# A change to a kernel

A Trainium2 kernel in raw Bass. Each change is traced through the code before it is run; then its result is given, and at the end why.

## The inputs

From the reference program:

~~~python
D_MODEL = 1024
BATCH = 1
SEQ = 512
DEPTH = 1
HEAD_DIM = 64
DSA_HEADS = 8
DSA_Q_RANK = 256
DSA_KV_RANK = 128
IDX_HEADS = 4
IDX_DIM = 64
DSA_TOPK_MAX = 256
MOBA_HEADS = 8
MOBA_BLOCK = 256
MOBA_TOPK = 3
D_FF = 2816
N_MOD = 9
DSA_Q_CHUNK = 128
MOBA_Q_CHUNK = 16
EPS = 1e-6
DSA_WIDTH = DSA_HEADS * HEAD_DIM
MOBA_WIDTH = MOBA_HEADS * HEAD_DIM
IN_SPLITS = (DSA_Q_RANK, DSA_KV_RANK, IDX_DIM, IDX_HEADS, MOBA_WIDTH, MOBA_WIDTH, MOBA_WIDTH, D_MODEL, D_MODEL)
IN_WIDTH = DSA_Q_RANK + DSA_KV_RANK + IDX_DIM + IDX_HEADS + 3 * MOBA_WIDTH + 2 * D_MODEL
kernel_name = "hybrid_dsa_moba_macaron_adaln"
_drawn_inputs = setup_inputs
def setup_inputs(seed: int = 0) -> dict:
    key = jax.random.key(seed)
    ks = jax.random.split(key, 32)
    def nrm(k, shape, scale):
        return jax.random.normal(k, shape, jnp.float32) * scale
    def gain(k, shape):
        return 1.0 + 0.02 * jax.random.normal(k, shape, jnp.float32)
    L = DEPTH
    return {
        "x": nrm(ks[0], (BATCH, SEQ, D_MODEL), 1.0),
        "c": nrm(ks[1], (BATCH, D_MODEL), 1.0),
        "w_ada": nrm(ks[2], (L, D_MODEL, N_MOD * D_MODEL), 0.1 * D_MODEL ** -0.5),
        "b_ada": nrm(ks[3], (L, N_MOD * D_MODEL), 0.01),
        "g_ffn1": gain(ks[4], (L, D_MODEL)),
        "w1_ffn1": nrm(ks[5], (L, D_MODEL, D_FF), D_MODEL ** -0.5),
        "w3_ffn1": nrm(ks[6], (L, D_MODEL, D_FF), D_MODEL ** -0.5),
        "w2_ffn1": nrm(ks[7], (L, D_FF, D_MODEL), D_FF ** -0.5),
        "g_mix": gain(ks[8], (L, D_MODEL)),
        "w_in": nrm(ks[9], (L, D_MODEL, IN_WIDTH), D_MODEL ** -0.5),
        "g_cq": gain(ks[10], (L, DSA_Q_RANK)),
        "g_ckv": gain(ks[11], (L, DSA_KV_RANK)),
        "g_kidx": gain(ks[12], (L, IDX_DIM)),
        "b_kidx": nrm(ks[13], (L, IDX_DIM), 0.01),
        "w_uq": nrm(ks[14], (L, DSA_Q_RANK, DSA_HEADS, HEAD_DIM), DSA_Q_RANK ** -0.5),
        "w_qidx": nrm(ks[15], (L, DSA_Q_RANK, IDX_HEADS, IDX_DIM), DSA_Q_RANK ** -0.5),
        "w_uk": nrm(ks[16], (L, DSA_KV_RANK, DSA_HEADS, HEAD_DIM), DSA_KV_RANK ** -0.5),
        "w_uv": nrm(ks[17], (L, DSA_KV_RANK, DSA_HEADS, HEAD_DIM), DSA_KV_RANK ** -0.5),
        "w_proj_dsa": nrm(ks[18], (L, DSA_WIDTH, D_MODEL), DSA_WIDTH ** -0.5),
        "w_proj_moba": nrm(ks[19], (L, MOBA_WIDTH, D_MODEL), MOBA_WIDTH ** -0.5),
        "w_out": nrm(ks[20], (L, D_MODEL, D_MODEL), D_MODEL ** -0.5),
        "g_ffn2": gain(ks[21], (L, D_MODEL)),
        "w1_ffn2": nrm(ks[22], (L, D_MODEL, D_FF), D_MODEL ** -0.5),
        "w3_ffn2": nrm(ks[23], (L, D_MODEL, D_FF), D_MODEL ** -0.5),
        "w2_ffn2": nrm(ks[24], (L, D_FF, D_MODEL), D_FF ** -0.5),
        "g_final": gain(ks[25], (D_MODEL,)),
    }
def setup_inputs(seed=0):
    import zlib
    import numpy as np
    out = dict(_drawn_inputs(seed))
    spreads = {}
    factors = {'g_ffn1': 2.668, 'g_ckv': 8.0, 'b_kidx': 2.989, 'g_ffn2': 7.078, 'g_final': 2.799}
    for name, (base, spread) in spreads.items():
        noise = np.random.default_rng([zlib.crc32(name.encode()), seed]).standard_normal(out[name].shape)
        drawn = base * np.exp(spread * noise) if base else spread * noise
        out[name] = __import__('jax').numpy.asarray(drawn.astype(out[name].dtype))
    for name, factor in factors.items():
        out[name] = (out[name] * factor).astype(out[name].dtype)
    return out
~~~

## The kernel

This version passes the check below. Parts that the changes do not touch are left out, as marked.

~~~python
from contextlib import ExitStack
import concourse.bass as bass
from concourse import mybir
F32 = mybir.dt.float32
F32R = mybir.dt.float32r
ALU = mybir.AluOpType
ACT = mybir.ActivationFunctionType
AX = mybir.AxisListType
P = 128
SEQ = 512
D_MODEL = 1024
D_FF = 2816
HEADS = 8
HEAD_DIM = 64
IDX_HEADS = 4
TOPK = 128
EPS = 1e-6
KD = D_MODEL // P
KF = D_FF // P
KH = KF // 2
QT = SEQ // P
HP = HEADS // 2
N_MOD = 9
RAW = 4
SPL = 2
U_UP = [0, 108]
U_DOWN = [44, 152]
U_LAT = 60
U_QKV = 64
U_GATE = 76
U_MERGE = 92
U_OUT = 100
QKV_COL = 452
R_BADA, R_G1, R_GM, R_G2, R_GF, R_CQ, R_CKV, R_C, R_GK, R_BK = 0, 72, 80, 88, 96, 104, 106, 107, 115, 116
N_ROWS = 117
ADA_FIRST = 2 * KD
ADA_GROUPS = 4
N_ADA = N_MOD * KD - ADA_FIRST
MASKED = -1.0e30
FUTURE = -3.0e38
TAKEN = -3.3e38
def build_layer(nc, x_in, c_in, w_ada, b_ada, g_ffn1, w1_ffn1, w3_ffn1, w2_ffn1, g_mix, w_in, g_cq, g_ckv,
# ... lines 43 to 45 left out
    with ctx:
        base = -(-nc.sbuf_base // 64) * 64
        def at(name, shape, offset, dt=F32):
            return nc.alloc_sbuf_tensor_at(name, [P] + shape, dt, offset=base + offset)
# ... lines 50 to 55 left out
        big = 94208
# ... lines 57 to 72 left out
        mq = at("mq", [HP, SEQ], big + 38912)
        mk = at("mk", [HP, SEQ], big + 47104)
        mv = at("mv", [QT, SEQ], big + 55296)
        mvT = at("mvT", [HP, SEQ], big + 92160)
        lat_sq = at("lat_sq", [3, SEQ], big + 63488)
        relu = at("relu", [3, SEQ], big + 63488)
        prob = [at(f"prob{i}", [SEQ], big + (63488, 65536, 67584, 110592)[i]) for i in range(4)]
        probT = at("probT", [2, SEQ], big + 69632)
        kw = at("kw", [QT, 68], big + 71680)
        max8 = at("max8", [3, 8], big + 73728)
        gate = [at(f"gate{g}", [SEQ], big + (75776 + 2048 * g if g < KD else 38912 + 2048 * (g - KD))) for g in range(2 * KD)]
        o_hi = [at(f"o_hi{p}", [SEQ], big + (92160 + 2048 * p if p < HP else 55296 + 2048 * (p - HP)), F32R)
                for p in range(2 * HP)]
        o_lo = [at(f"o_lo{p}", [SEQ], big + (100352 + 2048 * p if p < HP else (24576, 26624, 28672, 108544)[p - HP]), F32R)
                for p in range(2 * HP)]
        cq = at("cq", [2, SEQ], big + 75776)
        ckv = at("ckv", [SEQ], big + 79872)
        kiw = at("kiw", [SEQ], big + 81920)
        s_uq = at("s_uq", [2, SEQ], big + 83968)
# ... lines 92 to 99 left out
        msc = big + 114688
        ident = at("ident", [P], msc)
# ... lines 102 to 106 left out
        c_act = at("c_act", [KD], msc + 2880)
        a_mul = at("a_mul", [3, KD], msc + 2944)
        o_mul = at("o_mul", [3, KD], msc + 3072)
        stats = at("stats", [QT, 6], msc + 3200)
        mean = at("mean", [QT, 2], msc + 3328)
        k_rstd = at("k_rstd", [QT, 2], msc + 3392)
        widx = at("widx", [QT, IDX_HEADS], msc + 3456)
        nmax = at("nmax", [4, 1], msc + 3520)
        psumq = at("psumq", [4, 1], msc + 3552)
        rsum = at("rsum", [4, 1], msc + 3584)
        eps = at("eps", [1], msc + 3616)
        warm = at("warm", [1], msc + 3648)
        rtok = at("rtok", [QT], msc + 3680)
        tsum = at("tsum", [QT], msc + 3744)
        lat_rt = at("lat_rt", [2, QT], msc + 3712)
        ps = ctx.enter_context(nc.psum_tensor("ps", [P, 8, SEQ], F32))
        B_SUM, B_MOD = 4, 5
        def sem(name):
            return ctx.enter_context(nc.semaphore(name))
        x_in_sem = [sem(f"x_in{t}") for t in range(QT)]
        x_even = sem("x_even")
        s_rows = sem("s_rows")
        raw_in = [sem(f"raw_in{r}") for r in range(RAW)]
        hi_done = sem("hi_done")
        lo_done = sem("lo_done")
        unit_done = sem("unit_done")
# ... lines 133 to 166 left out
        evac = sem("evac")
# ... lines 168 to 181 left out
        vt_done = sem("vt_done")
        causal_done = sem("causal_done")
        dist_done = sem("dist_done")
        tk_step = sem("tk_step")
        s_psum = sem("s_psum")
        s_used = sem("s_used")
        m_done = sem("m_done")
        e_done = sem("e_done")
        r_done = sem("r_done")
        p_done = sem("p_done")
        pt_psum = sem("pt_psum")
        pt_done = sem("pt_done")
        pv_done = sem("pv_done")
        ohi_done = sem("ohi_done")
        olo_done = sem("olo_done")
        sg_done = sem("sg_done")
        mg_free = sem("mg_free")
        mg_y = sem("mg_y")
        yhi_done = sem("yhi_done")
        ylo_done = sem("ylo_done")
        fin_done = sem("fin_done")
        fin_psum = sem("fin_psum")
        fin_tok = sem("fin_tok")
# ... lines 205 to 207 left out
        def ktiles(w):
            return w.rearrange("(k p) n -> p k n", p=P)
# ... lines 210 to 214 left out
        def nk_of(u):
            return KH if U_DOWN[0] <= u < U_LAT or u >= U_DOWN[1] else KD
        N_UNITS = U_DOWN[1] + 2 * KD
        def done(u):
            return u + 1 + SPL
        def split(u):
            return u + 1 + RAW
        def load_unit(sp, u, j, first, second, nk):
            sp.wait_ge(lo_done, u + 1)
            dst = raw[j][:, 0:nk * P].rearrange("p (k n) -> p k n", k=nk)
            m = first.shape[1]
            sp.dma_start(dst[:, 0:m], first).then_inc(raw_in[j], 16)
            sp.dma_start(dst[:, m:nk], second).then_inc(raw_in[j], 16)
        def load_cols(sp, u, j, w, col, k0, nk):
            m = nk // 2
            load_unit(sp, u, j, w[:, k0:k0 + m, bass.ds(col, P)], w[:, k0 + m:k0 + nk, bass.ds(col, P)], nk)
        def arrivals(u4):
            return 32 * (u4 + 1)
        def split_hi(act, u4, j, nk):
            act.wait_ge(raw_in[j], arrivals(u4))
            act.wait_ge(unit_done, 4 * u4 + j + 1)
            nc.scalar.activation(w_hi[j % SPL][:, 0:nk * P], raw[j][:, 0:nk * P], ACT.Copy).then_inc(hi_done, 1)
        def split_lo(dve, u4, j, nk):
            dve.wait_ge(hi_done, 4 * u4 + j + 1)
            nc.vector.tensor_tensor(w_lo[j % SPL][:, 0:nk * P], raw[j][:, 0:nk * P],
                                    w_hi[j % SPL][:, 0:nk * P].bitcast(F32), ALU.subtract).then_inc(lo_done, 1)
        def hi_u(act, u):
            if u < N_UNITS:
                split_hi(act, u // 4, u % 4, nk_of(u))
        def lo_u(dve, u):
            if u < N_UNITS:
                split_lo(dve, u // 4, u % 4, nk_of(u))
        def mm3(bank, j, kk, rhs_hi, rhs_lo, start, stop):
            hi = w_hi[j % SPL][:, kk * P:(kk + 1) * P]
            lo = w_lo[j % SPL][:, kk * P:(kk + 1) * P]
            nc.tensor.matmul(ps[:, bank, :], hi, rhs_hi, start=start, stop=False)
            nc.tensor.matmul(ps[:, bank, :], hi, rhs_lo, start=False, stop=False)
            return nc.tensor.matmul(ps[:, bank, :], lo, rhs_hi, start=False, stop=stop)
        def unit(bank, j, rhs_hi, rhs_lo, nk=KD, k0=0, start=True, stop=True):
            for kk in range(nk):
                last = mm3(bank, j, kk, rhs_hi[:, k0 + kk, :], rhs_lo[:, k0 + kk, :],
                           start and kk == 0, stop and kk == nk - 1)
            return last
        def act_square(act, n, k):
            act.wait_ge(x_done, KD * n + k + 1)
            if k >= 2:
                act.wait_ge(acc_done, 6 * (n - 1) + k - 1)
            nc.scalar.activation(tmp[:, k % 2, :], xT[:, k, :], ACT.Square).then_inc(sq_done, 1)
        def dve_square_sum(dve, n, k):
            if not 1 <= k < KD - 1:
                return
            dve.wait_ge(sq_done, KD * (n - 1) + k + 1)
            if k > 1:
                dve.wait_ge(acc_done, 6 * (n - 1) + k - 1)
            nc.vector.tensor_tensor(tmp[:, 2, :], tmp[:, 2 if k > 1 else 0, :], tmp[:, k % 2, :], ALU.add)\
                .then_inc(acc_done, 1)
        def pe_keep_busy(count):
            for _ in range(count):
                nc.tensor.matmul(ps[:, 7, 0:P], ident[:, :], ones[:, :], start=True, stop=True)
        def pe_token_sums(pe, n):
            pe.wait_ge(acc_done, 6 * n)
            pe.wait_ge(sq_done, KD * n)
            for t in range(QT):
                nc.tensor.matmul(ps[:, B_SUM, t:t + 1], tmp[:, 2, t * P:(t + 1) * P], ones[:, 0:1], start=True, stop=False)
                last = nc.tensor.matmul(ps[:, B_SUM, t:t + 1], tmp[:, (KD - 1) % 2, t * P:(t + 1) * P], ones[:, 0:1],
                                        start=False, stop=True)
            last.then_inc(sum_done, 1)
        def pe_sum(pe, n):
            if n:
                pe_keep_busy(8)
                pe_token_sums(pe, n)
                pe_keep_busy(6)
            pe.wait_ge(diag_done, n + 1)
            nc.tensor.matmul(ps[:, B_SUM, :], ones[:, :], tmp[:, 3, :], start=True, stop=True).then_inc(row_done, 1)
            if n:
                pe_keep_busy(10)
        def act_warm(act, func):
            act.wait_ge(const_done, 2)
            nc.scalar.activation(warm[:, :], eps[:, :], func)
        def act_sqrt(act, n):
            if n:
                act.wait_ge(sum_done, n)
            else:
                act.wait_ge(tok_sum, QT)
            nc.scalar.activation(rtok[:, :], ps[:, B_SUM, 0:QT] if n else tsum[:, :], ACT.Sqrt, bias=eps[:, :], scale=1.0 / D_MODEL)\
                .then_inc(sqrt_done, 1)
        def dve_diag(dve, dst, r, done_sem, count):
            nc.vector.reciprocal(r, r).then_inc(rstd_done, 1)
            dve.wait_ge(rstd_done, count)
            nc.vector.tensor_tensor(dst.rearrange("p (t n) -> p t n", t=QT), ident[:, :].unsqueeze(1).broadcast_to([P, QT, P]),
                                    r.unsqueeze(2).broadcast_to([P, QT, P]), ALU.mult).then_inc(done_sem, 1)
        def dve_rstd(dve, n):
            dve.wait_ge(sqrt_done, n + 1)
            dve_diag(dve, tmp[:, 3, :], rtok[:, :], diag_done, n + 1 + (2 if n > 1 else 0))
            dve.wait_ge(row_done, n + 1)
        def dve_scaled(n, k):
            nc.vector.scalar_tensor_tensor(nrm[:, k % 4, :], ps[:, B_SUM, :], a_mul[:, n, k:k + 1], xT[:, k, :],
                                           ALU.mult, ALU.mult).then_inc(u_done, 1)
        def dve_low(dve, n, k):
            dve.wait_ge(hhi_done, KD * n + k + 1)
            nc.vector.scalar_tensor_tensor(h_lo[:, k, :], nrm[:, k % 4, :], mods[:, 24 * n + k:24 * n + k + 1],
                                           h_hi[:, k, :].bitcast(F32), ALU.add, ALU.subtract).then_inc(hlo_done, 1)
        def dve_h(dve, n):
            dve_rstd(dve, n)
            dve_scaled(n, 0)
            for k in range(1, KD):
                dve_scaled(n, k)
                dve_low(dve, n, k - 1)
            dve_low(dve, n, KD - 1)
        def act_h(act, n):
            act_sqrt(act, n)
            for k in range(KD):
                act.wait_ge(u_done, KD * n + k + 1)
                nc.scalar.activation(h_hi[:, k, :], nrm[:, k % 4, :], ACT.Identity,
                                     bias=mods[:, 24 * n + k:24 * n + k + 1]).then_inc(hhi_done, 1)
            if n == 2:
                act_warm(act, ACT.Silu)
        def load_rows(eng, vectors):
            for r, src in vectors:
                v = src[0].rearrange("(r n) -> r n", n=P)
                eng.dma_start(rows[r:r + v.shape[0], :], v).then_inc(s_rows, 16)
        def sp_ffn(sp, f, first):
            with sp.Fori(first, KF // 2) as i:
                for j in range(4):
                    load_cols(sp, U_UP[f] + 4 * i + j, j, w_up[f][j % 2], i * (2 * P) + (j // 2) * P, 0, KD)
            with sp.Fori(0, KD // 2) as i:
                for j in range(4):
                    load_cols(sp, U_DOWN[f] + 4 * i + j, j, w_dn[f], i * (2 * P) + (j // 2) * P, (j % 2) * KH, KH)
        def pe_ada(pe, n, slot):
            pe.wait_ge(ada_sum, n + 1)
            nc.tensor.matmul(ps[:, B_MOD, bass.ds(n + ADA_FIRST, 1)], ada_acc[:, slot, :], ones[:, 0:1],
                             start=True, stop=True).then_inc(ada_used, 1)
        def pe_first_pair(pe, u, ready, at_, bank=0):
            lag = 5
            pe.wait_ge(lo_done, split(u))
            for kk in range(KD + lag):
                for q, k in ((0, kk), (1, kk - lag)):
                    if q == 0 and k < KD:
                        pe.wait_ge(ready, at_ + k + 1)
                    if q == 1 and k == 0:
                        pe.wait_ge(lo_done, split(u + 1))
                    if 0 <= k < KD:
                        last = mm3(bank + q, u + q, k, h_hi[:, k, :], h_lo[:, k, :], k == 0, k == KD - 1)
                        if k == KD - 1:
                            last.then_inc(unit_done, 1)
        def pe_ffn(pe, f):
            def up(i, j):
                pe.wait_ge(lo_done, U_UP[f] + 4 * i + j + 1 + RAW)
                if j % 2 == 0:
                    pe.wait_ge(g_done, KF * f + 2 * i + j // 2 + 1)
                unit(j, j, h_hi, h_lo).then_inc(unit_done, 1)
# ... lines 366 to 401 left out
        def pe_token_major(pe, d, slot):
            pe.wait_ge(fin_done, d + 1)
            pe.wait_ge(g_done, 2 * KF + 2)
            for t in range(QT):
                last = nc.tensor.transpose(ps[:, 2 + slot, t * P:(t + 1) * P], fin[:, slot, t * P:(t + 1) * P], ident[:, :])
            last.then_inc(fin_psum, 1)
# ... lines 408 to 421 left out
        def act_ada(act, n, slot):
            if not isinstance(n, int) or n >= 4:
                act.wait_ge(ada_sum, n - 3)
            act.dma_start(ada[:, slot], w_ada_v[:, :, bass.ds(n * P + ADA_FIRST * P, P)]).then_inc(ada_in[slot], 16)
        def dve_pair(dve, f, i, jp, nk):
            pair = KF * f + 2 * i + jp
            for q in (2, 3):
                split_lo(dve, U_UP[f] // 4 + i + (jp == 1), (2 * jp + q) % 4, nk)
            dve.wait_ge(silu_done, pair + 1)
            dve.wait_ge(unit_done, U_UP[f] + 4 * i + 2 * jp + 2 + SPL)
            nc.vector.tensor_tensor(tmp[:, 2 + jp, :], tmp[:, jp, :], ps[:, 2 * jp + 1, :],
                                    ALU.mult).then_inc(g_done, 1)
            dve.wait_ge(ghi_done, pair + 1)
            nc.vector.tensor_tensor(g_lo[:, bass.ds(2 * i + jp, 1), :], tmp[:, 2 + jp:3 + jp, :],
                                    g_hi[:, bass.ds(2 * i + jp, 1), :].bitcast(F32), ALU.subtract).then_inc(glo_done, 1)
        def pairs(eng, f, step):
            with eng.Fori(0, KF // 2 - 1) as i:
                step(eng, f, i, 0, KD)
                step(eng, f, i, 1, KD)
            step(eng, f, KF // 2 - 1, 0, KD)
            step(eng, f, KF // 2 - 1, 1, KH)
        def act_down(act, f):
            for d in range(KD):
                hi_u(act, U_DOWN[f] + 2 * d + 2)
                if f == 0 and d < 4:
                    act_ada(act, 2 * KF + 4 + 2 * d, (2 * d) % 4)
                    act_ada(act, 2 * KF + 5 + 2 * d, (2 * d + 1) % 4)
                if d == KD - 1:
                    act_warm(act, ACT.Sqrt)
                act_square(act, 1 + 2 * f, d)
                if f:
                    act_final(act, d)
                hi_u(act, U_DOWN[f] + 2 * d + 3)
        def act_final(act, d):
            if d >= 2:
                act.wait_ge(fin_psum, d - 1)
            nc.scalar.activation(fin[:, d % 2, :], xT[:, d, :], ACT.Copy, scale=cols[:, R_GF + d:R_GF + d + 1])\
                .then_inc(fin_done, 1)
            if d:
                act_token_major(act, d - 1)
        def act_token_major(act, d):
            act.wait_ge(fin_psum, d + 1)
            nc.scalar.activation(out_tok[:, :, d * P:(d + 1) * P], ps[:, 2 + d % 2, :].rearrange("p (t n) -> p t n", t=QT),
                                 ACT.Copy).then_inc(fin_tok, 1)
        def residual(dve, n, d, bank):
            nc.vector.scalar_tensor_tensor(xT[:, d, :], ps[:, bank, :], o_mul[:, n, d:d + 1], xT[:, d, :],
                                           ALU.mult, ALU.add).then_inc(x_done, 1)
        def dve_down(dve, f):
            if f == 0:
                dve_gate(dve)
            for d in range(KD):
                lo_u(dve, U_DOWN[f] + 2 * d + 2)
                dve_square_sum(dve, 1 + 2 * f, d - 1)
                dve.wait_ge(unit_done, done(U_DOWN[f] + 2 * d + 1))
                residual(dve, 2 * f, d, d % 2)
                lo_u(dve, U_DOWN[f] + 2 * d + 3)
        def dve_gate(dve):
            dve.wait_ge(ada_used, 2 + 2 * KF)
            nc.vector.tensor_tensor(mods[:, 16:24], ps[:, B_MOD, 16:24], cols[:, 16:24], ALU.add).then_inc(mod_done, 1)
            dve.wait_ge(mod_done, 1)
            nc.vector.tensor_scalar(o_mul[:, 0, :], mods[:, 16:24], 0.5, 0.5, ALU.mult, ALU.add).then_inc(mod_done, 1)
            dve.wait_ge(mod_done, 2)
        def dve_mods(dve):
            dve.wait_ge(ada_used, 2 + N_MOD * KD - ADA_FIRST)
            nc.vector.tensor_tensor(mods[:, 24:72], ps[:, B_MOD, 24:72], cols[:, 24:72], ALU.add).then_inc(mod_done, 1)
            dve.wait_ge(mod_done, 3)
            nc.vector.tensor_scalar(o_mul[:, 1, :], mods[:, 40:48], 1.0, None, ALU.add).then_inc(mod_done, 1)
            nc.vector.tensor_scalar(o_mul[:, 2, :], mods[:, 64:72], 0.5, 0.5, ALU.mult, ALU.add).then_inc(mod_done, 1)
            for n, r in ((1, R_GM), (2, R_G2)):
                nc.vector.scalar_tensor_tensor(a_mul[:, n, :], mods[:, 24 * n + 8:24 * n + 16], 1.0, cols[:, r:r + KD],
                                               ALU.add, ALU.mult).then_inc(mod_done, 1)
            dve.wait_ge(mod_done, 7)
        steps = [(b, hp, e, c) for b in range(2) for hp in range(HP) for e in range(2) for c in range(QT)]
        NST = len(steps)
        B_S, B_T, B_O = (0, 1), (2, 3), (6, 7)
        OUT_BANK = (2, 3, 0, 1)
        GATE_TILES = 2 * KD * KD
        gate_tiles, given = [], 0
        for n in range(NST + 5):
            take = min(3 if n < 18 else 2 if n < 46 else 1, GATE_TILES - given)
            gate_tiles.append(range(given, given + take))
            given += take
        assert given == GATE_TILES
        def gates_ended(n):
            return [i // KD for i in gate_tiles[n] if i % KD == KD - 1] if 0 <= n < NST + 5 else []
        def mod0_col(r):
            return (KD if r % 2 == 0 else 0) + 4 * (r // 2)
        def mod0_before(r):
            return 3 * (r // 2) + 2 * (r % 2)
        block = ctx.enter_context(nc.Block())
        @block.sync
        def _(sp):
            load_rows(sp, ((R_C, c_in), (R_BADA, b_ada), (R_G1, g_ffn1), (R_GM, g_mix), (R_G2, g_ffn2)))
            for t in range(QT):
                sp.dma_start(x_tok[:, t, :], x_in[0, t * P:(t + 1) * P, :]).then_inc(x_in_sem[t], 16)
            def ada_group(r):
                c = (r // 2) * 4 * P + (D_MODEL if r % 2 == 0 else 0)
                for half in range(2):
                    k = half * KD // 2
                    sp.dma_start(ada0[:, r, k:k + KD // 2, :], w_ada_v[:, k:k + KD // 2, c:c + 4 * P])\
                        .then_inc(ada0_in[r][half], 16)
            ada_group(0)
            ada_group(1)
# ... lines 525 to 533 left out
            for q in range(4):
                load_cols(sp, U_QKV + q, q, w_in_v, QKV_COL + q * P, 0, KD)
            sp.wait_ge(unit_done, done(U_LAT - 1))
            sp.dma_start(s_uq[:], w_uq[0].rearrange("(k p) h d -> p k (h d)", p=P)).then_inc(small_in, 16)
            sp.dma_start(s_qidx[:], w_qidx[0].rearrange("(k p) h d -> p k (h d)", p=P)).then_inc(small_in, 16)
# ... lines 539 to 548 left out
            for t in range(QT):
                sp.wait_ge(fin_act if t % 2 == 0 else fin_dve, t // 2 + 1)
                sp.dma_start(out[0, t * P:(t + 1) * P, :], out_tok[:, t, :]).then_inc(s_out, 16)
            sp.wait_ge(s_out, 16 * QT)
        @block.tensor
        def _(pe):
# ... lines 555 to 568 left out
            def group_row(r):
                pe.wait_ge(ada0_in[r][1], 16)
                for k in range(KD // 2, KD):
                    nc.tensor.matmul(ps[0:1, 6 + r % 2, :], c_act[:, k:k + 1], ada0[:, r, k, :], start=k == KD // 2, stop=False)
            def group_columns(r):
                pe.wait_ge(dve_ada, KD // 2 * (r + 1))
                nc.tensor.matmul(ps[0:1, 6 + r % 2, :], ones[:, 0:1], ada0[:, r, KD // 2 - 1, :], start=False, stop=True)\
                    .then_inc(row_psum, 1)
                pe.wait_ge(row_copied, r + 1)
                if r:
                    pe.wait_ge(mod0_done, mod0_before(r - 1) + 1)
                for q in range(4):
                    n = mod0_col(r) + q
                    last = nc.tensor.matmul(ps[:, B_MOD, n:n + 1], mod_row[0:1, r % 2, q * P:(q + 1) * P], ones[0:1, 0:1],
                                            start=True, stop=True)
                last.then_inc(ada0_sum, 1)
# ... lines 585 to 597 left out
            def single(u):
                pe.wait_ge(lo_done, split(u))
                if u >= U_LAT + 4:
                    pe.wait_ge(evac, u - U_LAT - 3)
                for kk in range(KD):
                    last = mm3(u % 4, u, kk, h_hi[:, kk, :], h_lo[:, kk, :], kk == 0, kk == KD - 1)
                last.then_inc(unit_done, 1)
# ... lines 605 to 660 left out
            def value_tile(t):
                if t == 0:
                    pe.wait_ge(evac, 16)
                if t >= 2:
                    pe.wait_ge(vt_done, t - 1)
                for hp in range(HP):
                    last = nc.tensor.transpose(ps[:, B_O[t % 2], hp * P:(hp + 1) * P], mvT[:, hp, t * P:(t + 1) * P], ident[:, :])
                last.then_inc(vt_psum, 1)
            def gate_tile(i):
                g, kk = i // KD, i % KD
                if kk == 0:
                    pe.wait_ge(lo_done, split(U_GATE + g))
                    if g < 2:
                        pe.wait_ge(is_relu, 3 * IDX_HEADS)
                    else:
                        pe.wait_ge(evac, 16 + g - 1)
                last = mm3(4 + g % 2, g, kk, h_hi[:, kk, :], h_lo[:, kk, :], kk == 0, kk == KD - 1)
                if kk == KD - 1:
                    last.then_inc(unit_done, 1)
            def scores(n):
                b, hp, e, c = steps[n]
                q, k = ((mq, mk), (dq, dk))[b]
                if n >= 2:
                    pe.wait_ge(s_used, n - 1)
                o = 64 * e
                nc.tensor.matmul(ps[:, B_S[n % 2], 0:(c + 1) * P], q[o:o + 64, hp, c * P:(c + 1) * P],
                                 k[o:o + 64, hp, 0:(c + 1) * P], start=True, stop=True).then_inc(s_psum, 1)
            def transposes(n):
                c = steps[n][3]
                pe.wait_ge(p_done, n + 1)
                if n >= 2:
                    pe.wait_ge(pt_done, n - 1)
                for s in range(c + 1):
                    last = nc.tensor.transpose(ps[:, B_T[n % 2], s * P:(s + 1) * P], prob[n % 4][:, s * P:(s + 1) * P], ident[:, :])
                last.then_inc(pt_psum, 1)
            def values(n):
                b, hp, e, c = steps[n]
                v = (mv, dv)[b]
                pair = HP * b + hp
                pe.wait_ge(pt_done, n + 1)
                if n == 0:
                    pe.wait_ge(vt_done, QT)
                if pair >= 2 and e == 0 and c == 0:
                    pe.wait_ge(olo_done, pair - 1)
                for s in range(c + 1):
                    last = nc.tensor.matmul(ps[64 * e:64 * e + 64, B_O[pair % 2], c * P:(c + 1) * P],
                                            v[:, s, hp * P + 64 * e:hp * P + 64 * e + 64], probT[:, n % 2, s * P:(s + 1) * P],
                                            start=s == 0, stop=s == c)
                last.then_inc(pv_done, 1)
            for n in range(NST + 5):
                if n < NST:
                    scores(n)
                for i in gate_tiles[n][:2]:
                    gate_tile(i)
                if 3 <= n < NST + 3:
                    transposes(n - 3)
                for i in gate_tiles[n][2:]:
                    gate_tile(i)
                if n < QT:
                    value_tile(n)
                if 4 <= n < NST + 4:
                    values(n - 4)
            for q in range(KD):
                pe.wait_ge(lo_done, split(U_MERGE + q))
                if q < 2:
                    pe.wait_ge(evac, 31 + q)
                else:
                    pe.wait_ge(mg_free, 2 * (q - 1))
                for half in (1, 0):
                    for kk in range(HP):
                        tile = (1 - half) * HP + kk
                        pe.wait_ge(olo_done, 2 * HP if half == 0 else HP)
                        last = mm3(4 * half + q % 2, q, half * HP + kk, o_hi[tile][:, :], o_lo[tile][:, :], kk == 0, kk == HP - 1)
                last.then_inc(unit_done, 1)
            pe_first_pair(pe, U_OUT, ylo_done, 0, OUT_BANK[0])
            for q in range(2, KD):
                pe.wait_ge(lo_done, split(U_OUT + q))
                if q < 4:
                    pe.wait_ge(mg_free, 2 * KD)
                else:
                    pe.wait_ge(x_done, 2 * KD + q - 3)
                unit(OUT_BANK[q % 4], q, h_hi, h_lo).then_inc(unit_done, 1)
            pe_sum(pe, 2)
            pe_ffn(pe, 1)
            pe_token_sums(pe, 3)
        @block.scalar
        def _(act):
            load_rows(act, ((R_CQ, g_cq), (R_CKV, g_ckv)))
            act.dma_start(rows[R_GF:R_GF + KD, :], g_final.rearrange("(r n) -> r n", n=P)).then_inc(s_rows, 16)
            for r, src in ((R_GK, g_kidx), (R_BK, b_kidx)):
                for half in range(2):
                    act.dma_start(rows[r:r + 1, 64 * half:64 * half + 64], src).then_inc(s_rows, 16)
            act.wait_ge(cols_done, 1)
            nc.scalar.activation(c_act[:, :], cols[:, R_C:R_C + KD], ACT.Silu).then_inc(cact_done, 1)
# ... lines 755 to 759 left out
            for k in range(0, KD, 2):
                act.wait_ge(xt_psum, k + 1)
                nc.scalar.activation(xT[:, k, :], ps[:, k % 4, :], ACT.Copy).then_inc(x_even, 1)
            def row_copy(r):
                act.wait_ge(row_psum, r + 1)
                nc.scalar.activation(mod_row[0:1, r % 2, :], ps[0:1, 6 + r % 2, :], ACT.Copy).then_inc(row_copied, 1)
            row_copy(0)
            row_copy(1)
            for k in range(KD):
                act.wait_ge(u_done, k + 1)
                act.wait_ge(mod0_done, mod0_before(2 if k < 4 else 4))
                nc.scalar.activation(h_hi[:, k, :], nrm[:, k % 4, :], ACT.Identity, bias=mods[:, k:k + 1]).then_inc(hhi_done, 1)
                if k == 3:
# ... lines 773 to 780 left out
            act_h(act, 1)
            def copy_out(u, dst, func=ACT.Copy, scale=1.0):
                act.wait_ge(unit_done, done(u))
                nc.scalar.activation(dst, ps[:, u % 4, :], func, scale=scale).then_inc(evac, 1)
            def relus():
                n = 0
                for c in range(1, QT):
                    for h in range(IDX_HEADS):
                        act.wait_ge(is_psum, n + 1)
                        if n >= 3:
                            act.wait_ge(is_acc, n - 2)
                        nc.scalar.activation(relu[:, n % 3, 0:(c + 1) * P], ps[:, 4 + n % 3, 0:(c + 1) * P], ACT.Relu,
                                             scale=(IDX_HEADS * 64) ** -0.5).then_inc(is_relu, 1)
                        n += 1
# ... lines 795 to 815 left out
            def exps(n):
                c = steps[n][3]
                act.wait_ge(m_done, n + 1)
                nc.scalar.activation(prob[n % 4][:, 0:(c + 1) * P], prob[n % 4][:, 0:(c + 1) * P], ACT.Exp,
                                     bias=nmax[:, n % 4, :], accum_out=psumq[:, n % 4, :]).then_inc(e_done, 1)
            def copies(n):
                c = steps[n][3]
                act.wait_ge(pt_psum, n + 1)
                if n >= 2:
                    act.wait_ge(pv_done, n - 1)
                nc.scalar.activation(probT[:, n % 2, 0:(c + 1) * P], ps[:, B_T[n % 2], 0:(c + 1) * P], ACT.Copy)\
                    .then_inc(pt_done, 1)
            def o_high(pair):
                act.wait_ge(pv_done, 8 * (pair + 1))
                nc.scalar.activation(o_hi[pair][:, :], ps[:, B_O[pair % 2], :], ACT.Copy).then_inc(ohi_done, 1)
            for n in range(NST + 5):
                if 3 <= n < NST + 3:
                    copies(n - 3)
                if n < NST:
                    exps(n)
                if n >= 12 and (n - 12) % 8 == 0:
                    o_high((n - 12) // 8)
                for g in gates_ended(n - 1):
                    hi_u(act, U_GATE + g + 2)
                    nc.scalar.activation(gate[g][:, :], ps[:, 4 + g % 2, :], ACT.Copy).then_inc(evac, 1)
            def sigmoids(q):
                for g in (q, KD + q):
                    nc.scalar.activation(gate[g][:, :], gate[g][:, :], ACT.Sigmoid).then_inc(sg_done, 1)
            act.wait_ge(evac, 32)
            sigmoids(0)
            for q in range(KD):
# ... lines 847 to 849 left out
                act.wait_ge(mg_y, q + 1)
                nc.scalar.activation(h_hi[:, q, :], mrg[:, q % 2, 2, :], ACT.Copy).then_inc(yhi_done, 1)
            for q in range(KD):
                if q == KD - 1:
# ... lines 854 to 865 left out
            for t in (0, 2):
                nc.scalar.activation(out_tok[:, t, :], out_tok[:, t, :], ACT.Copy, scale=rtok[:, t:t + 1]).then_inc(fin_act, 1)
        @block.vector
        def _(dve):
# ... lines 870 to 883 left out
            def ada_chain(r):
                dve.wait_ge(ada0_in[r][0], 16)
                nc.vector.tensor_scalar(ada0[:, r, 0, :], ada0[:, r, 0, :], c_act[:, 0:1], None, ALU.mult).then_inc(dve_ada, 1)
                for k in range(1, KD // 2):
                    dve.wait_ge(dve_ada, KD // 2 * r + k)
                    nc.vector.scalar_tensor_tensor(ada0[:, r, k, :], ada0[:, r, k, :], c_act[:, k:k + 1], ada0[:, r, k - 1, :],
                                                   ALU.mult, ALU.add).then_inc(dve_ada, 1)
# ... lines 891 to 967 left out
            for c in range(1, QT):
                w = (c + 1) * P
                for h in range(IDX_HEADS):
                    sc = score[:, c - 1, 0:w]
                    dve.wait_ge(is_relu, n + 1)
                    if h == 0:
                        nc.vector.tensor_scalar(sc, relu[:, n % 3, 0:w], widx[:, c, 0:1], None, ALU.mult).then_inc(is_acc, 1)
                    else:
                        dve.wait_ge(is_acc, n)
                        nc.vector.scalar_tensor_tensor(sc, relu[:, n % 3, 0:w], widx[:, c, h:h + 1], sc,
                                                       ALU.mult, ALU.add).then_inc(is_acc, 1)
                    n += 1
            def select(i):
                for c in range(3):
                    dve.wait_ge(tk_step, 3 * i + 1 + c)
                    row = score[:, c, 0:(c + 2) * P]
                    if i % 2 == 0:
                        nc.vector.max(max8[:, c, :], row).then_inc(tk_step, 1)
                    else:
                        nc.vector.match_replace(row, max8[:, c, :], row, TAKEN).then_inc(tk_step, 1)
            dve.wait_ge(causal_done, 3)
            selected = 0
# ... lines 990 to 994 left out
            def mask():
                tk = 3 + 6 * 16
                dve.wait_ge(tk_step, tk)
                for c in range(3):
                    w = (c + 2) * P
                    nc.vector.tensor_scalar(score[:, c, 0:w], score[:, c, 0:w], TAKEN, MASKED, ALU.not_equal, ALU.mult)\
                        .then_inc(tk_step, 1)
                for c in range(3):
                    w = (c + 2) * P
                    dve.wait_ge(tk_step, tk + 1 + c)
                    nc.vector.tensor_tensor(score[:, c, 0:w], score[:, c, 0:w], dist[:, SEQ - w:SEQ], ALU.add).then_inc(tk_step, 1)
                dve.wait_ge(tk_step, tk + 6)
            def biased(n):
                b, hp, e, c = steps[n]
                w = (c + 1) * P
                slope = 2.0 ** (-8.0 * (2 * hp + e + 1) / HEADS)
                d = score[:, c - 1, 0:w] if b and c else dist[:, SEQ - w:SEQ]
                dve.wait_ge(s_psum, n + 1)
                if n >= 4:
                    dve.wait_ge(pt_psum, n - 3)
                nc.vector.scalar_tensor_tensor(prob[n % 4][:, 0:w], d, slope, ps[:, B_S[n % 2], 0:w],
                                               ALU.mult, ALU.add).then_inc(s_used, 1)
                dve.wait_ge(s_used, n + 1)
                nc.vector.tensor_reduce(nmax[:, n % 4, :], prob[n % 4][:, 0:w], AX.X, ALU.max, negate=True).then_inc(m_done, 1)
            def normalise(n):
                w = (steps[n][3] + 1) * P
                dve.wait_ge(e_done, n + 1)
                nc.vector.reciprocal(rsum[:, n % 4, :], psumq[:, n % 4, :]).then_inc(r_done, 1)
                dve.wait_ge(r_done, n + 1)
                nc.vector.tensor_scalar(prob[n % 4][:, 0:w], prob[n % 4][:, 0:w], rsum[:, n % 4, :], None,
                                        ALU.mult).then_inc(p_done, 1)
            def o_low(pair):
                dve.wait_ge(ohi_done, pair + 1)
                nc.vector.tensor_tensor(o_lo[pair][:, :], ps[:, B_O[pair % 2], :], o_hi[pair][:, :].bitcast(F32),
                                        ALU.subtract).then_inc(olo_done, 1)
            dve.wait_ge(dist_done, 2)
            for n in range(NST + 5):
                if n == NST // 2:
                    mask()
                if n < NST:
                    biased(n)
                if 1 <= n < NST + 1:
                    normalise(n - 1)
                if n >= 12 and (n - 12) % 8 == 0:
                    o_low((n - 12) // 8)
                if n < QT:
                    dve.wait_ge(vt_psum, n + 1)
                    nc.vector.tensor_copy(mv[:, n, :], ps[:, B_O[n % 2], :]).then_inc(vt_done, 1)
                if selected < 2 * TOPK // 8:
                    select(selected)
                    selected += 1
                for g in gates_ended(n - 1):
                    lo_u(dve, U_GATE + g + 2)
            for q in range(KD):
                lo_u(dve, U_MERGE + q + 2)
                dve.wait_ge(unit_done, done(U_MERGE + q))
                dve.wait_ge(sg_done, 2 * q + 2)
                m = mrg[:, q % 2]
                nc.vector.tensor_tensor(m[:, 0, :], ps[:, q % 2, :], gate[q][:, :], ALU.mult).then_inc(mg_free, 1)
                nc.vector.tensor_tensor(m[:, 1, :], ps[:, 4 + q % 2, :], gate[KD + q][:, :], ALU.mult).then_inc(mg_free, 1)
                dve.wait_ge(mg_free, 2 * q + 2)
                nc.vector.tensor_tensor(m[:, 2, :], m[:, 0, :], m[:, 1, :], ALU.add).then_inc(mg_y, 1)
                dve.wait_ge(yhi_done, q + 1)
                nc.vector.tensor_tensor(h_lo[:, q, :], m[:, 2, :], h_hi[:, q, :].bitcast(F32), ALU.subtract).then_inc(ylo_done, 1)
            for q in range(KD):
                dve_square_sum(dve, 2, q - 1)
                dve.wait_ge(unit_done, done(U_OUT + q))
                residual(dve, 1, q, OUT_BANK[q % 4])
                lo_u(dve, U_OUT + q + 2)
# ... lines 1064 to 1066 left out
            dve.wait_ge(sqrt_done, 4)
            nc.vector.reciprocal(rtok[:, :], rtok[:, :]).then_inc(rstd_done, 1)
            dve.wait_ge(rstd_done, 6)
            dve.wait_ge(fin_tok, KD)
            for t in (1, 3):
                nc.vector.tensor_scalar(out_tok[:, t, :], out_tok[:, t, :], rtok[:, t:t + 1], None, ALU.mult).then_inc(fin_dve, 1)
        @block.gpsimd
        def _(pool):
            nc.gpsimd.memset(ident[:, :], 1.0).then_inc(const_step, 1)
            pool.wait_ge(const_step, 1)
            nc.gpsimd.affine_select(out=ident[:, :], in_=ident[:, :], compare_op=ALU.is_equal, fill=0.0, base=0,
                                    pattern=[[-1, P]], channel_multiplier=1).then_inc(const_done, 1)
            def column_tile(a, last_out, step, at_, wait_last=None):
                nc.gpsimd.tensor_tensor(a, a, c_act[:, :].unsqueeze(2).broadcast_to([P, KD, P]), ALU.mult)\
                    .then_inc(step, 1)
                for r, m in enumerate((4, 2)):
                    pool.wait_ge(step, at_ + r + 1)
                    nc.gpsimd.tensor_tensor(a[:, 0:m, :], a[:, 0:m, :], a[:, m:2 * m, :], ALU.add).then_inc(step, 1)
                pool.wait_ge(step, at_ + 3)
                if wait_last is not None:
                    pool.wait_ge(*wait_last)
                return nc.gpsimd.tensor_tensor(last_out, a[:, 0, :], a[:, 1, :], ALU.add)
            def chunk(i, n, j, arrival):
                pool.wait_ge(ada_in[j], arrival)
                column_tile(ada[:, j], ada_acc[:, j % 2, :], ada_step, 3 * n, (ada_used, n + 1)).then_inc(ada_sum, 1)
# ... lines 1092 to 1111 left out
_INS = ["x", "c", "w_ada", "b_ada", "g_ffn1", "w1_ffn1", "w3_ffn1", "w2_ffn1", "g_mix", "w_in", "g_cq", "g_ckv",
        "g_kidx", "b_kidx", "w_uq", "w_qidx", "w_uk", "w_uv", "w_proj_dsa", "w_proj_moba", "w_out", "g_ffn2",
        "w1_ffn2", "w3_ffn2", "w2_ffn2", "g_final"]
def kernel(**inputs):
# ... lines 1116 to 1121 left out
    for name in _INS:
        a = _np.ascontiguousarray(inputs[name])
        arrays[f"in_{name}"] = a
        args.append(nc.dram_tensor(f"in_{name}", a.shape, _mybir.dt.from_np(a.dtype), kind="ExternalInput").ap())
    args.append(nc.dram_tensor("out_x", inputs["x"].shape, _mybir.dt.float32, kind="ExternalOutput").ap())
# ... lines 1127 to 1130 left out
~~~

## The check

Each version is built for the chip and then run in the instruction-level simulator with its race detector on. The run must end, and the outputs must be finite and agree with the reference within bounds. A version can fail by a data race, a semaphore race, a deadlock, NaN or inf, wrong values, a read of memory that it has not written, or a refusal by the build. The simulator fills memory that was never written with NaN and refuses most reads of bytes that still belong to an earlier tile. The race detector takes semaphore waits and drains, with what follows from them, as order. Queue order serves between TensorE's matmuls and transposes, except in the row-tile case below; on another engine it does not order a compute instruction's write after an earlier compute instruction's read, whatever the distance. It also counts as data races, when nothing orders them, two engines on one PSUM bank and 32-partition quadrant, reads included; two matmuls from different row tiles of one tiling mode into one bank and quadrant; and two Pool instructions in which different Q7 cores both read or both write the same 16 partitions, the cores being counted from each operand's start partition. A wait on an engine's compute instruction covers its earlier compute instructions. Most reads of SBUF or PSUM bytes last written under another tensor's name are refused, padding included.

## Change 1, to the kernel above

~~~diff
--- before.py
+++ after.py
@@ -79,7 +79,7 @@
         prob = [at(f"prob{i}", [SEQ], big + (63488, 65536, 67584, 110592)[i]) for i in range(4)]
         probT = at("probT", [2, SEQ], big + 69632)
         kw = at("kw", [QT, 68], big + 71680)
-        max8 = at("max8", [3, 8], big + 73728)
+        o_tok = [at(f"o_tok{i}", [QT, P], big + (73728, 112640)[i]) for i in range(2)]
         gate = [at(f"gate{g}", [SEQ], big + (75776 + 2048 * g if g < KD else 38912 + 2048 * (g - KD))) for g in range(2 * KD)]
         o_hi = [at(f"o_hi{p}", [SEQ], big + (92160 + 2048 * p if p < HP else 55296 + 2048 * (p - HP)), F32R)
                 for p in range(2 * HP)]
@@ -113,11 +113,12 @@
         widx = at("widx", [QT, IDX_HEADS], msc + 3456)
         nmax = at("nmax", [4, 1], msc + 3520)
         psumq = at("psumq", [4, 1], msc + 3552)
-        rsum = at("rsum", [4, 1], msc + 3584)
+        rsum = at("rsum", [8, 1], msc + 3584)
         eps = at("eps", [1], msc + 3616)
         warm = at("warm", [1], msc + 3648)
         rtok = at("rtok", [QT], msc + 3680)
         tsum = at("tsum", [QT], msc + 3744)
+        max8 = at("max8", [3, 8], msc + 3776)
         lat_rt = at("lat_rt", [2, QT], msc + 3712)
         ps = ctx.enter_context(nc.psum_tensor("ps", [P, 8, SEQ], F32))
         B_SUM, B_MOD = 4, 5
@@ -188,10 +189,11 @@
         m_done = sem("m_done")
         e_done = sem("e_done")
         r_done = sem("r_done")
-        p_done = sem("p_done")
         pt_psum = sem("pt_psum")
         pt_done = sem("pt_done")
         pv_done = sem("pv_done")
+        os_done = sem("os_done")
+        ot_psum = sem("ot_psum")
         ohi_done = sem("ohi_done")
         olo_done = sem("olo_done")
         sg_done = sem("sg_done")
@@ -493,17 +495,18 @@
             dve.wait_ge(mod_done, 7)
         steps = [(b, hp, e, c) for b in range(2) for hp in range(HP) for e in range(2) for c in range(QT)]
         NST = len(steps)
+        TAIL = 7
         B_S, B_T, B_O = (0, 1), (2, 3), (6, 7)
         OUT_BANK = (2, 3, 0, 1)
         GATE_TILES = 2 * KD * KD
         gate_tiles, given = [], 0
-        for n in range(NST + 5):
+        for n in range(NST + TAIL):
             take = min(3 if n < 18 else 2 if n < 46 else 1, GATE_TILES - given)
             gate_tiles.append(range(given, given + take))
             given += take
         assert given == GATE_TILES
         def gates_ended(n):
-            return [i // KD for i in gate_tiles[n] if i % KD == KD - 1] if 0 <= n < NST + 5 else []
+            return [i // KD for i in gate_tiles[n] if i % KD == KD - 1] if 0 <= n < NST + TAIL else []
         def mod0_col(r):
             return (KD if r % 2 == 0 else 0) + 4 * (r // 2)
         def mod0_before(r):
@@ -687,7 +690,7 @@
                                  k[o:o + 64, hp, 0:(c + 1) * P], start=True, stop=True).then_inc(s_psum, 1)
             def transposes(n):
                 c = steps[n][3]
-                pe.wait_ge(p_done, n + 1)
+                pe.wait_ge(e_done, n + 1)
                 if n >= 2:
                     pe.wait_ge(pt_done, n - 1)
                 for s in range(c + 1):
@@ -696,18 +699,32 @@
             def values(n):
                 b, hp, e, c = steps[n]
                 v = (mv, dv)[b]
-                pair = HP * b + hp
                 pe.wait_ge(pt_done, n + 1)
                 if n == 0:
                     pe.wait_ge(vt_done, QT)
-                if pair >= 2 and e == 0 and c == 0:
-                    pe.wait_ge(olo_done, pair - 1)
+                if n >= 8:
+                    pe.wait_ge(os_done, n - 7)
                 for s in range(c + 1):
-                    last = nc.tensor.matmul(ps[64 * e:64 * e + 64, B_O[pair % 2], c * P:(c + 1) * P],
-                                            v[:, s, hp * P + 64 * e:hp * P + 64 * e + 64], probT[:, n % 2, s * P:(s + 1) * P],
-                                            start=s == 0, stop=s == c)
+                    last = nc.tensor.matmul(ps[:, B_O[0], (n % 8) * 64:(n % 8 + 1) * 64], probT[:, n % 2, s * P:(s + 1) * P],
+                                            v[:, s, hp * P + 64 * e:hp * P + 64 * e + 64], start=s == 0, stop=s == c)
                 last.then_inc(pv_done, 1)
-            for n in range(NST + 5):
+            def pair_output(pair):
+                pe.wait_ge(os_done, 8 * (pair + 1))
+                if pair:
+                    pe.wait_ge(olo_done, pair)
+                for c in range(QT):
+                    last = nc.tensor.transpose(ps[:, B_O[1], c * P:(c + 1) * P], o_tok[pair % 2][:, c, :], ident[:, :])
+                last.then_inc(ot_psum, 1)
+            def branch_half(q, half):
+                pe.wait_ge(lo_done, split(U_MERGE + q))
+                if half and q < 2:
+                    pe.wait_ge(evac, 31 + q)
+                pe.wait_ge(olo_done, HP if half else 2 * HP)
+                for kk in range(HP):
+                    tile = (1 - half) * HP + kk
+                    last = mm3(4 * half + q % 2, q, half * HP + kk, o_hi[tile][:, :], o_lo[tile][:, :], kk == 0, kk == HP - 1)
+                return last
+            for n in range(NST + TAIL):
                 if n < NST:
                     scores(n)
                 for i in gate_tiles[n][:2]:
@@ -720,18 +737,18 @@
                     value_tile(n)
                 if 4 <= n < NST + 4:
                     values(n - 4)
+                if n >= 13 and (n - 13) % 8 == 0:
+                    pair_output((n - 13) // 8)
+                if n >= NST:
+                    for i in range(2):
+                        if n == NST + 1 + 2 * i:
+                            branch_half(i, 1)
             for q in range(KD):
-                pe.wait_ge(lo_done, split(U_MERGE + q))
-                if q < 2:
-                    pe.wait_ge(evac, 31 + q)
-                else:
+                if q >= 2:
                     pe.wait_ge(mg_free, 2 * (q - 1))
-                for half in (1, 0):
-                    for kk in range(HP):
-                        tile = (1 - half) * HP + kk
-                        pe.wait_ge(olo_done, 2 * HP if half == 0 else HP)
-                        last = mm3(4 * half + q % 2, q, half * HP + kk, o_hi[tile][:, :], o_lo[tile][:, :], kk == 0, kk == HP - 1)
-                last.then_inc(unit_done, 1)
+                if q >= 2:
+                    branch_half(q, 1)
+                branch_half(q, 0).then_inc(unit_done, 1)
             pe_first_pair(pe, U_OUT, ylo_done, 0, OUT_BANK[0])
             for q in range(2, KD):
                 pe.wait_ge(lo_done, split(U_OUT + q))
@@ -826,15 +843,15 @@
                 nc.scalar.activation(probT[:, n % 2, 0:(c + 1) * P], ps[:, B_T[n % 2], 0:(c + 1) * P], ACT.Copy)\
                     .then_inc(pt_done, 1)
             def o_high(pair):
-                act.wait_ge(pv_done, 8 * (pair + 1))
-                nc.scalar.activation(o_hi[pair][:, :], ps[:, B_O[pair % 2], :], ACT.Copy).then_inc(ohi_done, 1)
-            for n in range(NST + 5):
+                act.wait_ge(ot_psum, pair + 1)
+                nc.scalar.activation(o_hi[pair][:, :], ps[:, B_O[1], :], ACT.Copy).then_inc(ohi_done, 1)
+            for n in range(NST + TAIL):
                 if 3 <= n < NST + 3:
                     copies(n - 3)
                 if n < NST:
                     exps(n)
-                if n >= 12 and (n - 12) % 8 == 0:
-                    o_high((n - 12) // 8)
+                if n >= 14 and (n - 14) % 8 == 0:
+                    o_high((n - 14) // 8)
                 for g in gates_ended(n - 1):
                     hi_u(act, U_GATE + g + 2)
                     nc.scalar.activation(gate[g][:, :], ps[:, 4 + g % 2, :], ACT.Copy).then_inc(evac, 1)
@@ -1016,27 +1033,33 @@
                                                ALU.mult, ALU.add).then_inc(s_used, 1)
                 dve.wait_ge(s_used, n + 1)
                 nc.vector.tensor_reduce(nmax[:, n % 4, :], prob[n % 4][:, 0:w], AX.X, ALU.max, negate=True).then_inc(m_done, 1)
+            def sum_inverse(n):
+                dve.wait_ge(e_done, n + 1)
+                nc.vector.reciprocal(rsum[:, n % 8, :], psumq[:, n % 4, :]).then_inc(r_done, 1)
             def normalise(n):
-                w = (steps[n][3] + 1) * P
-                dve.wait_ge(e_done, n + 1)
-                nc.vector.reciprocal(rsum[:, n % 4, :], psumq[:, n % 4, :]).then_inc(r_done, 1)
+                b, hp, e, c = steps[n]
+                dve.wait_ge(pv_done, n + 1)
                 dve.wait_ge(r_done, n + 1)
-                nc.vector.tensor_scalar(prob[n % 4][:, 0:w], prob[n % 4][:, 0:w], rsum[:, n % 4, :], None,
-                                        ALU.mult).then_inc(p_done, 1)
+                if n >= 16 and n % 8 == 0:
+                    dve.wait_ge(ot_psum, n // 8 - 1)
+                nc.vector.tensor_scalar(o_tok[n // 8 % 2][:, c, 64 * e:64 * e + 64], ps[:, B_O[0], (n % 8) * 64:(n % 8 + 1) * 64],
+                                        rsum[:, n % 8, :], None, ALU.mult).then_inc(os_done, 1)
             def o_low(pair):
                 dve.wait_ge(ohi_done, pair + 1)
-                nc.vector.tensor_tensor(o_lo[pair][:, :], ps[:, B_O[pair % 2], :], o_hi[pair][:, :].bitcast(F32),
+                nc.vector.tensor_tensor(o_lo[pair][:, :], ps[:, B_O[1], :], o_hi[pair][:, :].bitcast(F32),
                                         ALU.subtract).then_inc(olo_done, 1)
             dve.wait_ge(dist_done, 2)
-            for n in range(NST + 5):
+            for n in range(NST + TAIL):
                 if n == NST // 2:
                     mask()
                 if n < NST:
                     biased(n)
                 if 1 <= n < NST + 1:
-                    normalise(n - 1)
-                if n >= 12 and (n - 12) % 8 == 0:
-                    o_low((n - 12) // 8)
+                    sum_inverse(n - 1)
+                if 5 <= n < NST + 5:
+                    normalise(n - 5)
+                if n >= 14 and (n - 14) % 8 == 0:
+                    o_low((n - 14) // 8)
                 if n < QT:
                     dve.wait_ge(vt_psum, n + 1)
                     nc.vector.tensor_copy(mv[:, n, :], ps[:, B_O[n % 2], :]).then_inc(vt_done, 1)
~~~

### Trace

1. Hunks in order.
 - `max8` leaves big+73728. `o_tok[0]`, `o_tok[1]` take big+73728 and big+112640, [QT, P] each.
 - `rsum` grows to 8 columns at msc+3584; `max8` goes to msc+3776.
 - Semaphore `p_done` goes; `os_done` and `ot_psum` come.
 - `TAIL = 7` replaces 5 in the loop bounds and `gates_ended`.
 - `transposes` waits on `e_done`.
 - `values` swaps operands: out is `ps[:, 6, (n % 8) * 64 ...]`, queries on partitions.
 - `pair_output` transposes `o_tok` into bank 7.
 - `branch_half` splits the merge matmuls; half 1 of q = 0, 1 moves into the tail.
 - ACT `o_high` reads bank 7 after `ot_psum`, from n = 14.
 - DVE: `sum_inverse` at iteration n+1, `normalise` at n+5 (PSUM bank 6 into `o_tok`), `o_low` at 14, 22, and so on.

2. Space. `o_tok[0]` covers big+73728..75776 and ends where `gate[0]` starts. `o_tok[1]` covers 112640..114688, between prob3's end and msc. `rsum` covers 3584..3616, then `eps`. `lat_rt` ends at 3744, `tsum` at 3760, `max8` covers 3776..3872. The top is 94208 + 114688 + 3872 = 212768 past base. The Trainium skill gives about 208 KiB usable, 212992 bytes, so 224 bytes remain for any offset of the base; the kernel before reached 212656. The base value is not printed, and neither are some other tensor placements, so this stays a small open risk.

3. Operands of `values`. `probT` has keys on partitions and queries free, so the matmul gives [128 queries, 64 dims] from `v`'s keys. The output is 64 fp32 columns, eight slots filling 512 columns of bank 6. Could `start` at s = 0 damage neighbouring slots? The Trainium skill's PSUM page says the flag clears bits and not data. Each group ends before the next starts on PE, so no open group loses its bits.

4. Arithmetic. Unnormalised exp times v is scaled by 1/rowsum per query, which is a per-partition scalar now that queries are partitions. `o_tok` column 64*e + d within tile c, transposed, gives partitions 64*e + d and columns c*P, the layout the old code produced. The values are right.

5. `rsum` and `psumq` reuse. `exps(n+4)` overwrites `psumq` slot n%4 after `m_done` n+5, which comes from `biased(n+4)`, later on DVE than `sum_inverse(n)` at iteration n+1. `rsum` slot n%8 is rewritten by `sum_inverse(n+8)` at iteration n+9; `normalise(n)` ran at n+5, and DVE's own `s_used` waits in `biased` cover it. `prob` slot reuse waits `pt_psum` n-3, which follows its last reader now.

6. Deadlock around `pair_output(0)`. PE iteration 13 waits `os_done` 8, from `normalise(7)` in DVE iteration 12. That iteration needs `scores(12)` and `pt_psum` 9 (`transposes(8)`, PE iteration 11), both earlier. `o_low(0)` in DVE 14 needs ACT 14, which needs `biased(14)`, ahead of it. Last pair: PE 69 waits `os_done` 64 (DVE 68), ACT and DVE act at 70, and the bound is 71. No cycle appears.

7. Tail. Gate tiles are 54 by n = 17, 110 by n = 45, the last at n = 63. Gate 14 ends at n = 55, so unit 92 is split at 56; gate 15 ends at 63, so unit 93 is split at 64. `branch_half(0, 1)` at 65 and `branch_half(1, 1)` at 67 find weights in slots 0 and 1. They wait `evac` 31 and 32 for banks 4 and 5, and `olo_done` 4 for tiles 0..3. `branch_half(q, 0)` waits `olo_done` 8, so banks 0 and 1 are free.

8. Bank 7. `pair_output(p)` writes after `olo_done` p, so both readers of pair p-1 are finished. `o_high` waits `ot_psum`, `o_low` waits `ohi_done`. The `value_tile` copies out of banks 6 and 7 precede `values(0)` by `vt_done` 4.

9. Bank 6. Before the change, `values` filled one bank for eight steps while the readers of the other bank worked, and readers came only after `pv_done` 8(pair+1). Now DVE reads bank 6 at every step. PE has `if n >= 8: pe.wait_ge(os_done, n - 7)`, which guards only reuse of the same 64 columns. Is `normalise(n-1)` ordered against `values(n)`, which writes adjacent columns of the same bank and all four quadrants?
 - Read before write? `values(1)` is in PE iteration 5. Its wait is `pt_done` 2, from `copies(1)` in ACT iteration 4, which waits `pt_psum` 2. Earlier in PE iteration 5, `scores(5)` waits `s_used` 4, i.e. `biased(3)`. `normalise(0)` comes in DVE iteration 5, after `biased(5)`. None of these waits reaches it.
 - Write before read? `normalise(0)` waits `pv_done` 1 and `r_done` 1. `pv_done` 1 is `values(0)`, in PE iteration 4. `biased(5)` waits `s_psum` 6 and `pt_psum` 2, both ahead of `values(1)` on PE. Nothing forces `values(1)` to be complete.
 Both directions are open.

10. Could the gate path supply the missing order? In PE iteration 5, tiles 15, 16, 17 run. Tile 16 starts g = 2 and waits `lo_done` for unit 78, split in DVE iteration 3 after gate 0 ended at n = 2, and `evac` 17 from ACT. Both precede DVE iteration 5. A middle case, n = 20: `values(20)` waits `os_done` 13 and `pt_done` 21, while `normalise(19)` waits `pv_done` 20 and `r_done` 20, so the same gap stays. At the end, `values(63)` waits `os_done` 56 against `normalise(62)` waiting `pv_done` 63: open again. The Trainium skill states that TensorE writing and VectorE reading one bank and quadrant together raises a collision even on disjoint columns.

11. `o_tok` reuse. `normalise(16)` waits `ot_psum` 1 before rewriting `o_tok[0]`; `pair_output(0)` was its reader. That is sound.

12. Weighing. The values, the waits for a cycle and the slots hold. The fault met first is the PE write by `values(n)` into bank 6 beside the DVE read by `normalise(n-1)`, from `values(1)` and `normalise(0)` onward, with no wait in either direction. The small margin at the top of SBUF is only possible. The forecast is a data race by PSUM bank conflict.

Verdict before the run: it fails with a data race (chance of passing: 4 in 100).

### Result

The version failed with a data race.

~~~text
PsumBankConflict: PSUM bank conflict (core 0): DVE READ(ps) and the earlier PE WRITE(ps) both use PSUM bank 6, partitions 0-31, and nothing orders them: the earlier instruction is PE instruction #2282 and engine DVE is only synchronized with PE instructions through #2252.
Prior Instruction I-1949 :  PE Matmult out=[dt.float32@ps_set+3200:[[4096, 128], [1, 64]]] in=[dt.float32@mv_78_set+512:[[2048, 128], [1, 64]], dt.float32@probT_86_set+128:[[1024, 128], [1, 128]]] start_tensor_calc=False stop_tensor_calc=False tile_size=(128, 128) tile_position=(0, 0) 
Current Instruction I-5822 : DVE TensorScalarPtr wait:S[r_done]>=1 out=[dt.float32@o_tok0_88_set:[[512, 128], [1, 64]]] in=[dt.float32@ps_set+3072:[[4096, 128], [1, 64]], dt.float32@rsum_149_set:[[8, 128], [1, 1]]] op0=AluOpType.mult reverse0=False op1=AluOpType.bypass reverse1=False apply_transpose=False is_tensor_scalar_addr=False is_scalar_tensor_tensor=False is_tensor_tensor_scan=False negate_second_output=False  update:S[os_done]++1
~~~

## Trying a fix

Step 9 found this fault. Offset 3200 is 6*512 + 128, slot 2, and `mv` +512 is s = 1: `values(2)`, PE #2282. Offset 3072 is slot 0, read by `normalise(0)`; DVE knows PE only through #2252. `values(n)` must wait for `normalise(n-1)`.

~~~diff
--- before.py
+++ after.py
@@ -703,6 +703,6 @@
                 if n == 0:
                     pe.wait_ge(vt_done, QT)
-                if n >= 8:
-                    pe.wait_ge(os_done, n - 7)
+                if n:
+                    pe.wait_ge(os_done, n)
                 for s in range(c + 1):
                     last = nc.tensor.matmul(ps[:, B_O[0], (n % 8) * 64:(n % 8 + 1) * 64], probT[:, n % 2, s * P:(s + 1) * P],
~~~

`pv_done` puts the read of step n after its write, and `os_done` n now puts every write after the previous read, so bank 6 alternates. The new risk is a cycle: PE iteration n+4 waits for `normalise(n-1)` in DVE iteration n+4, whose needs, `scores(n+4)`, `transposes(n)` and `values(n-1)`, come earlier on PE. No cycle appears. A clash of `o_tok` with left-out placements could still show. Chance of passing: 87 in 100.

The patched version passed the check.

The run confirms that `os_done` n in `values(n)` closes both directions on bank 6 and brings no deadlock; the patched version was not run on a chip. It cures the fault without surplus order, since all steps write one bank. It gives up the overlap of `values(n)` with `normalise(n-1)` and keeps the rest of the change. The feared `o_tok` clash did not show; that risk rested on left-out placements.

## Why change 1 failed

The deciding rule is in the message, and step 10 gave its source: a TensorE write and a VectorE read of one bank and quadrant collide even at disjoint columns; the chip raises an error, and the colliding reads mostly get wrong data. A chip is exposed whenever the two overlap (not run).

Before the change, a bank was written again only two pairs later, after `olo_done` pair-1, which followed both readers of its earlier pair.

The trace in hindsight. Step 9 decided it: one bank, a write and a read at neighbouring columns, no wait either way. It counted with `values(1)` against `normalise(0)`; the message names the next step's write, and by a count back from #2282 `values(1)` also lies after #2252, so both are open. Step 10 correctly ruled out the gate waits.

The result settles step 2's doubt about 224 spare bytes: the build accepted the layout, though some placements it rested on are left out. The deadlock and value checks in steps 4, 6 and 7 were not reached by the failing run; the patched version keeps the tail schedule and the operand order and passed, which supports them in the simulator.

To carry over. When two engines use one PSUM bank and quadrant, as when a reader moves from once per group to once per step, check that each access by one is ordered against every access by the other, at any columns, and not only against reuse of the same columns.
